# A change to a kernel

A Trainium2 kernel in raw Bass. Each change is traced through the code before it is run; then its result is given, and at the end why.

## The inputs

From the reference program:

~~~python
D_MODEL = 1024
BATCH = 1
SEQ = 512
DEPTH = 2
HEAD_DIM = 64
MLA_HEADS = 8
MLA_NOPE = 64
MLA_ROPE = 32
MLA_V = 64
MLA_Q_LORA = 384
MLA_KV_LORA = 256
ROPE_THETA = 10000.0
SWA_HEADS = 8
SWA_KV_HEADS = 2
SWA_WINDOW = 128
REL_BUCKETS = 32
REL_MAX_DIST = 128
FOX_HEADS = 16
D_FF = 4 * D_MODEL
D_PLE = 256
BLOCK_Q = 128
DN_ALPHA = (2 * DEPTH) ** 0.25
DN_BETA = (8 * DEPTH) ** -0.25
NORM_EPS = 1e-5
NEG_INF = -1e30
N_EVEN = (DEPTH + 1) // 2
N_ODD = DEPTH // 2
EVEN_SPLIT = (MLA_Q_LORA, MLA_KV_LORA, MLA_ROPE, SWA_HEADS * HEAD_DIM,
              SWA_KV_HEADS * HEAD_DIM, SWA_KV_HEADS * HEAD_DIM)
EVEN_IN = MLA_Q_LORA + MLA_KV_LORA + MLA_ROPE + (SWA_HEADS + 2 * SWA_KV_HEADS) * HEAD_DIM
EVEN_MIX = MLA_HEADS * MLA_V + SWA_HEADS * HEAD_DIM
ODD_SPLIT = (FOX_HEADS * HEAD_DIM, FOX_HEADS * HEAD_DIM, FOX_HEADS * HEAD_DIM, FOX_HEADS)
ODD_IN = 3 * FOX_HEADS * HEAD_DIM + FOX_HEADS
ODD_MIX = FOX_HEADS * HEAD_DIM
DEPTH_2 = 1
GLA_HEADS = 4
GLA_DK = 64
def setup_inputs(seed=0):
    out = dict(first_inputs(seed))
    for name, value in second_inputs(seed + 1).items():
        if name != "x":
            out[name + "_2"] = value
    return out
def setup_inputs(seed=0):
    import zlib
    import numpy as np
    out = dict(_drawn_inputs(seed))
    spreads = {}
    factors = {'ev_q_norm': 8.0,
     'ev_kv_norm': 8.0,
     'ev_sinks': 32.602,
     'ple_b_gate': 7.487,
     'b_gate_2': 8.0,
     'gla_norm_g_2': 7.882,
     'norm2_g_2': 4.797,
     'norm_f_g_2': 22.575,
     'rel_bias': 3.003}
    for name, (base, spread) in spreads.items():
        noise = np.random.default_rng([zlib.crc32(name.encode()), seed]).standard_normal(out[name].shape)
        drawn = base * np.exp(spread * noise) if base else spread * noise
        out[name] = __import__('jax').numpy.asarray(drawn.astype(out[name].dtype))
    for name, factor in factors.items():
        out[name] = (out[name] * factor).astype(out[name].dtype)
    return out
~~~

## The kernel

This version passes the check below. Parts that the changes do not touch are left out, as marked.

~~~python
from contextlib import ExitStack
import numpy as np
import concourse.bass as bass
from concourse import mybir
F32 = mybir.dt.float32
F32R = mybir.dt.float32r
ALU = mybir.AluOpType
ACT = mybir.ActivationFunctionType
P = 128
S = 512
T = S // P
D = 1024
KD = D // P
# ... lines 14 to 21 left out
HD = 64
MLA_H, SWA_H, FOX_H = 8, 8, 16
# ... lines 24 to 30 left out
GLA_H, DK, DV, GCH = 4, 64, 128, 64
NCH = S // GCH
RANK = 16
# ... lines 34 to 38 left out
FIRST, CHUNKS = {}, 0
for _name, _n in STAGES:
    FIRST[_name] = CHUNKS
    CHUNKS += _n
CAUSAL_AT = [0, 128, 384, 768]
WINDOW_AT = [0, 128, 384, 640]
CAUSAL_S = [(0, 0), (2, 0), (0, 128), (1, 0)]
WINDOW_S = [(0, 0), (0, 128), (1, 0), (1, 256)]
CAUSAL_ORDER = [(3, 1), (0, 3), (2, 3), (1, 4)]
WINDOW_ORDER = [(0, 2), (1, 2), (2, 4), (3, 4)]
CAUSAL_T = [0, 512, 1024, 896]
WINDOW_T = [0, 256, 512, 768]
# ... lines 51 to 53 left out
FOX0 = 16
def kind_of(h):
    return "mla" if h < MLA_H else "swa" if h < FOX0 else "fox"
def block_order(kind):
    return WINDOW_ORDER if kind == "swa" else CAUSAL_ORDER
def item_slot(h):
    return h % 2 if h < MLA_H else h // 2 % 2
def prob_slots(h):
    return 3 if h < FOX0 else 4
def staged_count(h):
    return 2 * h if h < MLA_H else 2 * (MLA_H + (h - MLA_H) // 2)
# ... lines 65 to 72 stand in the diff
    def __call__(self, instruction):
        self.n += 1
        instruction.then_inc(self.sem, 1)
        self.engine.wait_ge(self.sem, self.n + self.extra)
    def mark(self, instruction):
        self.n += 1
        instruction.then_inc(self.sem, 1)
    def settled(self):
        self.engine.wait_ge(self.sem, self.n + self.extra)
    def stand(self):
        self.n += 1
        self.engine.sem_inc(self.sem, 1)
# ... lines 85 to 95 left out
def program(nc, d, out):
    ctx = ExitStack()
    with ctx:
        def sb(name, shape, dt=F32, at=ctx):
            return at.enter_context(nc.sbuf_tensor(name, shape, dt))
        def sem(name):
            return ctx.enter_context(nc.semaphore(name))
        X = sb("X", [P, T, D])
        XTH = sb("XTH", [P, KD, S], F32R)
        XTL = sb("XTL", [P, KD, S], F32R)
# ... lines 106 to 108 left out
        IDENT = sb("IDENT", [P, P])
# ... lines 110 to 115 left out
        GAINS = sb("GAINS", [P, 7, KD])
        BIASES = sb("BIASES", [P, 4, KD])
        ONE = sb("ONE", [P, 1])
        MV = sb("MV", [P, T, 2])
        STD = sb("STD", [P, T])
        RSTD = sb("RSTD", [P, T])
        MN = sb("MN", [P, 4, T])
        SM = sb("SM", [P, 4, T])
        ES = sb("ES", [P, 4, T])
        NB = sb("NB", [P, 4, T])
        PS = ctx.enter_context(nc.psum_tensor("PS", [P, 8, S], F32))
        PSF = PS[:, :, :].rearrange("p b n -> p (b n)")
# ... lines 128 to 148 left out
        gates.close()
        attend = ExitStack()
        AQH = sb("AQH", [P, 2, S], F32R, at=attend)
# ... lines 152 to 161 stand in the diff
        KM = sb("KM", [P, MLA_H, S], at=first)
        VM = sb("VM", [P, T, 512], at=first)
        QS = sb("QS", [P, T, S], at=first)
        KS = sb("KS", [P, S], at=first)
        VS = sb("VS", [P, T, P], at=first)
        BIAS = sb("BIAS", [P, SWA_H, 2 * P], at=first)
        GAIN = sb("GAIN", [P, 5], at=first)
        SINK = sb("SINK", [P, SWA_H], at=first)
# ... lines 170 to 176 left out
        QF = sb("QF", [P, KD, S], at=second)
        KF = sb("KF", [P, KD, S], at=second)
        VF = sb("VF", [P, T, D], at=second)
# ... lines 180 to 182 left out
        CTOK = sb("CTOK", [P, T, RANK], at=second)
# ... lines 184 to 192 left out
        YN = HT[:, 16:24, :].rearrange("p (t k) n -> p t (k n)", t=T)
# ... lines 194 to 253 left out
        def probs(h):
            return (PB1 if h < FOX0 else PB2)[:, h % prob_slots(h), :]
# ... lines 256 to 258 left out
        chunk_used = sem("chunk_used")
# ... lines 260 to 282 left out
        staged = sem("staged")
        vstaged = sem("values_staged")
        scored = sem("scored")
        masked = sem("masked")
# ... lines 287 to 301 stand in the diff
        gates_z = sem("fgate_z")
        gates_log = sem("fgate_log")
# ... lines 304 to 346 left out
        pool_own = sem("pool_own")
        block = ctx.enter_context(nc.Block())
# ... lines 349 to 362 stand in the diff
                if j >= RAW:
                    sp.wait_ge(lo_split, j - RAW + 1 + RAW * i)
                sp.dma_start(RW[:, j % RAW, :], d["stream"][RAW * i + j]).then_inc(landed[j % RAW], 16)
            for j in range(RAW):
                if j >= 2:
# ... lines 368 to 381 stand in the diff
                sp.dma_start(out[:, t, :], X[:, t, :]).then_inc(out_stored, 16)
            sp.wait_ge(out_stored, 16 * T)
        @block.gpsimd
        def _(pool):
            own = Order(pool, pool_own)
            def cut(i, j):
                pool.wait_ge(landed[j % RAW], 16 * (j // RAW + 1) + 16 * i)
                if j >= WS:
                    pool.wait_ge(chunk_used, j - WS + 1 + RAW * i)
                pool.sem_inc(hi_split, 1)
                pool.tensor_scalar(WH[:, j % WS, :], RW[:, j % RAW, :], 1.0, 1.0,
                                   ALU.mult, ALU.mult).then_inc(hi_split, 1)
                pool.wait_ge(hi_split, 2 * (j + 1) + 2 * RAW * i)
                pool.tensor_tensor(WL[:, j % WS, :], RW[:, j % RAW, :], WH[:, j % WS, :].bitcast(F32),
                                   ALU.subtract).then_inc(lo_split, 1)
# ... lines 397 to 407 stand in the diff
                stage(AKH[0:96, s, :], AKL[0:96, s, :], KM[0:96, h, :], staged)
            def stage_pair(s, q, k):
# ... lines 410 to 416 stand in the diff
            over_chunks(pool, RAW, FIRST["out0"] + WS - 1, cut)
            pool.wait_ge(plain_out, 4)
# ... lines 419 to 422 left out
            stage_values(0, VM[:, :, 0:P])
            for h in range(16):
                if h % 2 == 0 and h >= 6 and h < 14:
                    pool.wait_ge(scored, 4 * (h + 1) if h == 6 else 4 * h)
                    stage_pair(h // 2 % 2 ^ 1, QS[:, (h - 6) // 2, :], KS[:, :])
                elif h < 6:
                    pool.wait_ge(scored, 4 * (h + 1))
                    stage_mla(h + 2)
                if h % 2 == 0 and h >= 2:
                    if h >= 4:
                        pool.wait_ge(o_ready, h - 2)
                    p = h // 2
                    stage_values(p % 2, VM[:, :, p * P:(p + 1) * P] if p < 4 else VS[:, :, :])
            over_chunks(pool, FIRST["out0"] + WS - 1, FIRST["out1"] + WS - 1, cut)
            pool.wait_ge(evac, E_FOX - 2)
# ... lines 438 to 473 stand in the diff
            def mm(o, a, b, start, stop):
                return pe.matmul(o, a, b, start=start, stop=stop)
            def mm3(o, ah, al, bh, bl, start, stop):
                mm(o, ah, bh, start, False)
                mm(o, ah, bl, False, False)
                return mm(o, al, bh, False, stop)
            def chunk(c, r=0, ready=True):
                if ready:
                    pe.wait_ge(lo_split, c + 1 + r)
            def features(c, bank, r=0, new=0, freed=None, steps=None):
                columns, k_tiles = (0, P, 2 * P, 3 * P), KD
                for k in range(k_tiles):
# ... lines 486 to 496 left out
                    if k % 2:
                        x.then_inc(chunk_used, 1)
# ... lines 499 to 518 left out
            def wide(c, r, h, l, first, order=(0, 1, 2, 3), late=None):
                chunk(c, r)
                for t in order:
                    if late and t == order[2]:
                        pe.wait_ge(*late)
                    x = wide_tile(t, c, h, l, first, False)
                x.then_inc(chunk_used, 1)
            def wide_tile(t, c, h, l, first, last):
                ts = slice(t * P, (t + 1) * P)
                for n in range(2):
                    w = slice(UNIT * n, UNIT * (n + 1))
                    x = mm3(PS[:, 2 * t + n, :], h[:, ts], l[:, ts],
                            WH[:, c % WS, w], WL[:, c % WS, w], first, last)
                return x
            def wide_end(c, a, b, parts_ready=None):
                chunk(c)
                for t in (0, 1):
                    wide_tile(t, c, *a, False, False)
                if parts_ready:
                    pe.wait_ge(hs_ready, parts_ready)
                for t in range(T):
                    if t >= 2:
                        wide_tile(t, c, *a, False, False)
                    if t == 0:
                        h, l = b
                        pe.wait_ge(hi_split, 2 * (c + 2))
                        for n in range(2):
                            w = slice(UNIT * n, UNIT * (n + 1))
                            mm(PS[:, n, :], h[:, 0:P], WH[:, (c + 1) % WS, w], False, False)
                            mm(PS[:, n, :], l[:, 0:P], WH[:, (c + 1) % WS, w], False, False)
                        chunk(c + 1)
                        for n in range(2):
                            w = slice(UNIT * n, UNIT * (n + 1))
                            x = mm(PS[:, n, :], h[:, 0:P], WL[:, (c + 1) % WS, w], False, True)
# ... lines 553 to 571 stand in the diff
                    k0 = max(0, i - 1) * P if kind == "swa" else 0
                    n = (i + 1) * P - k0
                    bank, col = (WINDOW_S if kind == "swa" else CAUSAL_S)[i]
                    q = slice(i * P, (i + 1) * P)
                    o = PS[:, bank, col:col + n]
                    x = mm3(o, AQH[rows, s, q], AQL[rows, s, q], AKH[rows, s, k0:k0 + n],
                            AKL[rows, s, k0:k0 + n], True, kind != "fox")
# ... lines 579 to 591 stand in the diff
                    for kb in range(k0, i + 1):
                        o = 3 * S + to[kb] + P * (i - kb)
# ... lines 594 to 627 stand in the diff
                    if kind and t < T - 1:
                        pe.wait_ge(centred, 3 * n + t + 1)
                    elif kind:
# ... lines 631 to 633 left out
                    src = YN[:, t, :] if kind == "rms" else X[:, t, :]
# ... lines 635 to 753 left out
            for n in range(6):
# ... lines 755 to 764 left out
                if n % 2:
                    x.then_inc(chunk_used, 1)
            pe.wait_ge(evac, 4)
            pe.wait_ge(plain_out, 1)
            chunk(FIRST["kn"])
            for k in range(2):
                for m in range(4):
                    w = slice(UNIT * k + P * m, UNIT * k + P * (m + 1))
                    x = mm3(PS[:, m, :], WH[:, FIRST["kn"] % WS, w], WL[:, FIRST["kn"] % WS, w],
                            CTH[:, 3 + k, :], CTL[:, 3 + k, :], k == 0, k == 1)
            x.then_inc(chunk_used, 1)
            pe.wait_ge(evac, 5)
# ... lines 777 to 788 stand in the diff
            block_end(0, "out0", "up0", "down0", 8, 0, 32, 0)
            boundary(1)
            embedding(FIRST["ple0"], 0, 3)
            boundary(2)
            chunk0 = FIRST["fox"]
# ... lines 794 to 824 left out
            pe.wait_ge(evac, 9)
            tokens(chunk0 + 16, 0)
# ... lines 827 to 841 stand in the diff
            boundary(5)
            c = FIRST["gla"]
            features(c, 0, new=7)
            def low_rank(_):
                pe.wait_ge(evac, 13)
                pe.wait_ge(gla_prep, 1)
                for k in range(KD):
                    x = mm3(PS[:, 2, :], TWH[:, k, :], TWL[:, k, :], XTH[:, k, :], XTL[:, k, :],
# ... lines 850 to 868 left out
            def score(t):
# ... lines 870 to 872 left out
                for h in range(GLA_H):
                    rows, p = slice(DK * (h % 2), DK * (h % 2 + 1)), h // 2
# ... lines 875 to 879 left out
            def key_values(t):
# ... lines 881 to 883 left out
                for e in range(2):
                    rows = slice(GCH * e, GCH * (e + 1))
# ... lines 886 to 927 left out
        def _(ve):
            own = Order(ve, ve_own)
            M, A, SUB, MAX, MIN = ALU.mult, ALU.add, ALU.subtract, ALU.max, ALU.min
            def spread(ap, n, at=1):
                shape = list(ap.shape)
                return ap.unsqueeze(at).to_broadcast(shape[:at] + [n] + shape[at:])
# ... lines 934 to 977 left out
            ve.wait_ge(chunk_used, FIRST["uq"])
            ve.tensor_scalar(QS[:, 2:4, :], PS[:, 0:2, :], -HD ** -0.5, None, M)
            ve.tensor_scalar(QS[:, 0:2, :], PS[:, 6:8, :], -HD ** -0.5, None, M).then_inc(evac, 1)
            for f in range(5):
                ve.wait_ge(lat_hi, f + 1)
                ve.scalar_tensor_tensor(CTL[:, f, :], PS[:, 2 + f, :], GAIN[:, f:f + 1],
                                        CTH[:, f, :].bitcast(F32), M, SUB).then_inc(lat_lo, 1)
            for half in range(2):
                ve.wait_ge(chunk_used, FIRST["uq"] + 2 + half)
# ... lines 987 to 993 left out
                own(ve.tensor_tensor(QM[HD:96, hs, :], QM[HD:96, hs, :], ROT[HD:96, :, :], A))
            ve.wait_ge(chunk_used, FIRST["out0"])
            ve.wait_ge(plain_out, 3)
            for n, (hi, lo, src) in enumerate(((AQH, AQL, QM), (AKH, AKL, KM))):
                if n:
                    ve.wait_ge(plain_out, 4)
                own(ve.tensor_copy(hi[0:96, 0, :], src[0:96, 0, :]))
# ... lines 1001 to 1021 stand in the diff
                    bank, col = (WINDOW_S if kind == "swa" else CAUSAL_S)[i]
                    init = 3e38
                    if kind == "mla":
                        other = MASKROW[:, S - n:S]
                    elif kind == "swa":
                        g = swa_head(h)
# ... lines 1028 to 1087 stand in the diff
                layer = kind == "layer"
                def residual(t):
                    if add:
                        if t < T - 1:
                            ve.wait_ge(tile_done, 3 * added[0] + t + 1)
                        else:
                            ve.wait_ge(chunk_used, end)
                        a = ALPHA if layer else 1.0
                        if layer:
                            own(ve.scalar_tensor_tensor(X[:, t, :], X[:, t, :], a, PSF[:, D * t:D * (t + 1)],
                                                        M, A, accum_out=MV[:, t, 0:1]))
                            ve.tensor_scalar(MV[:, t, 0:1], MV[:, t, 0:1], -1.0 / D, None,
                                             M).then_inc(var_ready, 1)
                        else:
                            ve.scalar_tensor_tensor(X[:, t, :], X[:, t, :], a, PSF[:, D * t:D * (t + 1)],
                                                    M, A).then_inc(var_ready, 1)
                def scale(t):
# ... lines 1105 to 1107 left out
                def normed_tile(t):
                    x, scale_t, done = X[:, t, :], RSTD[:, t:t + 1], last_centred if t == T - 1 else centred
                    if layer:
                        ve.tensor_scalar(x, x, MV[:, t, 0:1], scale_t, A, M).then_inc(done, 1)
# ... lines 1112 to 1231 left out
            def pad_parts(hi, lo, src, done):
# ... lines 1233 to 1235 left out
                ve.tensor_tensor(lo[:, :, 0:RANK], src[:, :, :], hi[:, :, 0:RANK].bitcast(F32), SUB).then_inc(done, 1)
# ... lines 1237 to 1239 left out
            ve.wait_ge(chunk_used, c + 4)
            ve.tensor_scalar(QF[:, 0:4, :], PS[:, 0:4, :], -HD ** -0.5, None, M).then_inc(evac, 1)
# ... lines 1242 to 1249 left out
            ve.scalar_tensor_tensor(LF[:, :], LZ[:, :], 0.0, LA[:, :], MIN, SUB).then_inc(gates_log, 1)
            ve.wait_ge(chunk_used, c + 8)
            ve.tensor_scalar(QF[:, 4:8, :], PS[:, 4:8, :], -HD ** -0.5, None, M).then_inc(evac, 1)
            ve.wait_ge(gates_sum, 1)
            ve.tensor_copy(CC_ROWS[:, :], PS[0:RANK, 4, :]).then_inc(gates_rows, 1)
            ve.tensor_copy(CTOK[:, :, :].rearrange("p t h -> p (t h)"), PS[:, 5, 0:T * RANK]).then_inc(gates_rows, 1)
            ve.wait_ge(chunk_used, c + 12)
            ve.tensor_copy(KF[:, 0:4, :], PS[:, 0:4, :]).then_inc(evac, 1)
            ve.wait_ge(chunk_used, c + 16)
            ve.tensor_copy(KF[:, 4:8, :], PS[:, 4:8, :]).then_inc(evac, 1)
# ... lines 1260 to 1283 stand in the diff
            boundary(4, FIRST["ple1"])
            embedding(FIRST["ple1"], 1)
# ... lines 1286 to 1295 left out
            ve.wait_ge(chunk_used, c + 4)
# ... lines 1297 to 1306 left out
            ve.wait_ge(chunk_used, c + 8)
# ... lines 1308 to 1348 left out
            def states(t):
                ve.wait_ge(gla_kv, t + 1)
                for e in range(2):
# ... lines 1352 to 1358 left out
                    for p in range(2):
                        for j in range(2):
                            rows, w = slice(DK * j, DK * (j + 1)), slice(DV * j, DV * (j + 1))
# ... lines 1362 to 1422 left out
        def _(act):
            own = Order(act, act_own)
            F = ACT
# ... lines 1426 to 1440 left out
            for j in range(4):
                w = slice(2 * j, 2 * j + 2)
                act.wait_ge(xs_landed[j], 16)
                act.copy(XTH[:, w, :], XS[:, w, :]).then_inc(xt_hi, 1)
# ... lines 1445 to 1451 left out
            act.activation(CSTD[:, :], CMV[:, :, 1], F.Sqrt, bias=EPS[:, 0:1]).then_inc(lat_std, 1)
            for f in range(5):
                act.wait_ge(lat_turned, f + 1)
                act.activation(CTH[:, f, :], PS[:, 2 + f, :], F.Copy, scale=GAIN[:, f:f + 1]).then_inc(lat_hi, 1)
            for half in range(2):
                b = slice(4 * half, 4 * half + 4)
                act.wait_ge(chunk_used, FIRST["uq"] + 2 + half)
                act.activation(QM[0:HD, b, :], PS[0:HD, b, :], F.Copy, scale=-MLA_SCALE).then_inc(plain_out, 1)
# ... lines 1460 to 1471 stand in the diff
                    p = probs(h)[:, at[i]:at[i + 1]]
                    act.activation(p, p, F.Exp, bias=bias[:, s, i:i + 1], scale=-1.0,
                                   accum_out=SM[:, s, i:i + 1]).then_inc(expd, 1)
# ... lines 1475 to 1512 stand in the diff
                if BOUND[b][1] == "layer":
                    load(G[:, 1, :], d["bias_vecs"][n:n + 1, :].to_broadcast([P, D]), vec_landed)
            def boundary(b):
# ... lines 1516 to 1526 left out
                def copy_out(t, ks=slice(0, KD)):
                    act.wait_ge(x_turned, 4 * b + t + 1)
                    src = PSF[:, D * t:D * (t + 1)].rearrange("p (k n) -> p k n", k=KD)
                    act.copy(YT[:, ks, t * P:(t + 1) * P], src[:, ks, :]).then_inc(yt_copied, 1)
# ... lines 1531 to 1535 left out
                if b < 7:
                    copy_out(T - 2)
                    copy_out(T - 1, slice(0, KD // 2))
                    if kind:
                        act.wait_ge(yt_copied, 5 * b + 4)
                        for k in range(1, KD):
# ... lines 1542 to 1545 left out
                            if layer:
                                x = act.activation(y, y, F.Identity, bias=BIASES[:, n, k:k + 1],
                                                   scale=GAINS[:, n, k:k + 1])
# ... lines 1549 to 1553 left out
            def embedding_inputs(layer, tiles_split):
                act.wait_ge(hs_ready, tiles_split)
                load(ER[:, :, :], d["pt"][layer], gate_landed)
                load(BG[:, :], d["gate_bias"][layer:layer + 1, :].to_broadcast([P, D]), gate_landed)
            def embedding(layer):
                for half in range(2):
# ... lines 1560 to 1566 stand in the diff
            vectors(1)
            embedding_inputs(0, 32)
# ... lines 1569 to 1573 left out
            load(BF[:, :], d["b_forget"].to_broadcast([P, RANK]), fox_landed)
            load(STEPS[:, :], d["steps"], fox_landed)
            act.wait_ge(gates_z, 3)
            own(act.activation(LA[:, :], LA[:, :], F.Exp, scale=-1.0))
# ... lines 1578 to 1594 stand in the diff
            vectors(4)
            embedding_inputs(1, 64)
# ... lines 1597 to 1606 left out
            act.activation(GA[:, :, :], GA[:, :, :], F.Ln, bias=1.0).then_inc(gla_act, 1)
            act.wait_ge(chunk_used, FIRST["gla"] + 12)
            for t in range(T):
                act.activation(GG[:, t, :], PS[:, t, :], F.Silu).then_inc(mix_out, 1)
            act.wait_ge(gla_prep, 5)
            ends = BT[:, :, :].rearrange("p f (n c) -> p f n c", c=GCH)[:, :, :, GCH - 1]
            act.activation(QI[:, :, :], BT[:, :, :], F.Exp).then_inc(gla_act, 1)
            act.activation(DEC[:, :, :], ends, F.Exp)
            act.activation(KI[:, :, :], BT[:, :, :], F.Exp, scale=-1.0).then_inc(gla_act, 1)
            act.activation(KK[:, :, :], KK[:, :, :], F.Exp).then_inc(gla_act, 1)
            def copy_banks(o, chunks):
                act.wait_ge(chunk_used, chunks)
# ... lines 1619 to 1661 left out
def stream_of(i):
# ... lines 1663 to 1665 left out
    pairs = lambda v, ax: np.take(v, [j for p in range(4) for j in (p, p + 4)], axis=ax)
# ... lines 1667 to 1716 left out
def kernel(**inputs):
# ... lines 1718 to 1725 left out
    arrays["xt"] = tiled(i["x"][0].T)
# ... lines 1727 to 1746 left out
    rows = nc.dram_tensor("bias_rows", (P, SWA_H, 3 * P), F32, kind="Internal").ap()
# ... lines 1748 to 1751 left out
    d["gate_rows"] = nc.dram_tensor("gate_rows", (RANK, S), F32, kind="Internal").ap()
# ... lines 1753 to 1756 left out
~~~

## The check

Each version is built for the chip and then run in the instruction-level simulator with its race detector on. The run must end, and the outputs must be finite and agree with the reference within bounds. A version can fail by a data race, a semaphore race, a deadlock, NaN or inf, wrong values, a read of memory that it has not written, or a refusal by the build. The simulator fills memory that was never written with NaN and refuses most reads of bytes that still belong to an earlier tile. The race detector takes semaphore waits and drains, with what follows from them, as order. Queue order serves between TensorE's matmuls and transposes, except in the row-tile case below; on another engine it does not order a compute instruction's write after an earlier compute instruction's read, whatever the distance. It also counts as data races, when nothing orders them, two engines on one PSUM bank and 32-partition quadrant, reads included; two matmuls from different row tiles of one tiling mode into one bank and quadrant; and two Pool instructions in which different Q7 cores both read or both write the same 16 partitions, the cores being counted from each operand's start partition. A wait on an engine's compute instruction covers its earlier compute instructions. Most reads of SBUF or PSUM bytes last written under another tensor's name are refused, padding included.

## Change 1, to the kernel above

~~~diff
--- before.py
+++ after.py
@@ -65,8 +65,6 @@
 def swa_head(h):
     j = (h - MLA_H) // 2
     return j + 4 * (h % 2)
-def out_tile(h):
-    return h // 2 if h < FOX0 else (h - FOX0) // 2
 class Order:
     def __init__(self, engine, sem):
         self.engine, self.sem, self.n, self.extra = engine, sem, 0, 0
@@ -152,10 +150,11 @@
         AQL = sb("AQL", [P, 2, S], F32R, at=attend)
         AKH = sb("AKH", [P, 2, S], F32R, at=attend)
         AKL = sb("AKL", [P, 2, S], F32R, at=attend)
-        AVH = sb("AVH", [P, 2, T, P], F32R, at=attend)
-        AVL = sb("AVL", [P, 2, T, P], F32R, at=attend)
+        AV = sb("AV", [P, 2, T, 2, 2 * HD], F32R, at=attend)
         PTH = sb("PTH", [P, 2, 1280], F32R, at=attend)
         PTL = sb("PTL", [P, 2, 1280], F32R, at=attend)
+        OB = sb("OB", [P, T, HD], at=attend)
+        ON = sb("ON", [P, T, P], at=attend)
         first = ExitStack()
         PB1 = sb("PB1", [P, 3, 1280], at=first)
         QM = sb("QM", [P, MLA_H, S], at=first)
@@ -287,15 +286,15 @@
         sunk = sem("sinks_exp")
         biased = sem("exp_biases")
         expd = sem("exponentials")
-        summed = sem("exp_sums")
-        normed = sem("normalised")
-        last_normed = sem("last_normalised")
         turned = sem("probs_turned")
         pt_hi = sem("probs_hi")
         pt_lo = sem("probs_lo")
         o_ready = sem("head_out")
-        o_hi = sem("head_out_hi")
-        o_lo = sem("head_out_lo")
+        o_part = sem("head_out_part")
+        o_normed = sem("head_out_normalised")
+        o_turned = sem("pair_out_turned")
+        o_hi = sem("pair_out_hi")
+        o_lo = sem("pair_out_lo")
         bc_landed = [sem(f"bc_landed{j}") for j in range(2)]
         gates_logit = sem("fgate_logits")
         gates_ln = sem("fgate_ln")
@@ -349,14 +348,6 @@
         BOUND = [(True, "layer", 0), (True, "layer", 1), (False, None, None), (True, "layer", 2),
                  (True, "layer", 3), (False, "rms", 4), (True, "rms", 5), (True, "rms", 6)]
         Y_BASE = [0, 4, 8, 12, 16, 20, 20, 20]
-        def fox_heads(engine, body):
-            for h in (FOX0, FOX0 + 1):
-                body(h, 0)
-            with engine.Fori(0, 3) as r:
-                for h in range(FOX0 + 2, FOX0 + 6):
-                    body(h, r)
-            for h in (FOX0 + 14, FOX0 + 15):
-                body(h, 0)
         @block.sync
         def _(sp):
             def load(i, j):
@@ -368,14 +359,15 @@
                     sp.wait_ge(xs_landed[j - 2], 16)
                 load(0, j)
             over_chunks(sp, RAW, FIRST["out1"] + RAW, load)
-            def load_row(h, r):
+            def load_row(h):
                 if h == FOX0:
                     sp.wait_ge(rows_stored, 16)
                 if h >= FOX0 + 2:
-                    sp.wait_ge(masked, 4 * (h - 1) + 16 * r)
-                src = d["gate_rows"][bass.ds(h - FOX0 + 4 * r, 1), :].to_broadcast([P, S])
+                    sp.wait_ge(masked, 4 * (h - 1))
+                src = d["gate_rows"][h - FOX0:h - FOX0 + 1, :].to_broadcast([P, S])
                 sp.dma_start(BC[:, h % 2, :], src).then_inc(bc_landed[h % 2], 16)
-            fox_heads(sp, load_row)
+            for h in range(FOX0, FOX0 + FOX_H):
+                load_row(h)
             over_chunks(sp, FIRST["out1"] + RAW, CHUNKS, load)
             for t in range(T):
                 sp.wait_ge(y_ready, Y_BASE[7] + t + 1)
@@ -397,11 +389,6 @@
             def stage(hi, lo, src, done):
                 own(pool.tensor_scalar(hi, src, 1.0, 1.0, ALU.mult, ALU.mult))
                 pool.tensor_tensor(lo, src, hi.bitcast(F32), ALU.subtract).then_inc(done, 1)
-            def stage_looped(hi, lo, src, done):
-                own.stand()
-                own(pool.tensor_tensor(hi, src, ONE[:, 0:1].to_broadcast([P, S]), ALU.mult))
-                own.stand()
-                pool.tensor_tensor(lo, src, hi.bitcast(F32), ALU.subtract).then_inc(done, 1)
             def stage_mla(h):
                 s = h % 2
                 stage(AQH[0:96, s, :], AQL[0:96, s, :], QM[0:96, h, :], staged)
@@ -410,7 +397,7 @@
                 stage(AQH[:, s, :], AQL[:, s, :], q, staged)
                 stage(AKH[:, s, :], AKL[:, s, :], k, staged)
             def stage_values(s, v):
-                stage(AVH[:, s, :, :], AVL[:, s, :, :], v, vstaged)
+                stage(AV[:, s, :, :, 0:HD], AV[:, s, :, :, HD:], v.rearrange("p t (e n) -> p t e n", e=2), vstaged)
             own(pool.memset(ONE[:, :], 1.0))
             for j in range(RAW):
                 cut(0, j)
@@ -438,36 +425,15 @@
             stage_pair(0, QF[:, 0, :], KF[:, 0, :])
             pool.wait_ge(evac, E_FOX)
             stage_values(0, VF[:, :, 0:P])
-            def fox_stage(h, r):
-                if h % 2 == 0 and h < FOX0 + 14:
-                    n = (h + 2 - FOX0) // 2
-                    if h > FOX0:
-                        pool.wait_ge(scored, 4 * h + 16 * r)
-                    s = n % 2
-                    stage_looped(AQH[:, s, :], AQL[:, s, :], QF[:, n + 2 * r, :], staged)
-                    stage_looped(AKH[:, s, :], AKL[:, s, :], KF[:, n + 2 * r, :], staged)
-                if h % 2 == 0 and h > FOX0:
-                    pool.wait_ge(o_ready, h - 2 + 4 * r)
-                    n = (h - FOX0) // 2
-                    s, v = n % 2, VF[:, :, bass.ds(n * P + 2 * P * r, P)]
-                    own.stand()
-                    own(pool.tensor_tensor(AVH[:, s, :, :], v,
-                                           ONE[:, 0:1].unsqueeze(1).to_broadcast([P, T, P]), ALU.mult))
-                    own.stand()
-                    pool.tensor_tensor(AVL[:, s, :, :], v, AVH[:, s, :, :].bitcast(F32),
-                                       ALU.subtract).then_inc(vstaged, 1)
-            for h in (FOX0, FOX0 + 1):
-                fox_stage(h, 0)
-            n1 = own.n
-            with pool.Fori(0, 3) as r:
-                own.extra = 18 * r
-                for h in range(FOX0 + 2, FOX0 + 6):
-                    fox_stage(h, r)
-            own.extra = 0
-            assert own.n == n1 + 18
-            own.n += 36
-            for h in (FOX0 + 14, FOX0 + 15):
-                fox_stage(h, 0)
+            for h in range(FOX0, FOX0 + FOX_H, 2):
+                n = (h - FOX0) // 2
+                if n < 7:
+                    if n:
+                        pool.wait_ge(scored, 4 * h)
+                    stage_pair((n + 1) % 2, QF[:, n + 1, :], KF[:, n + 1, :])
+                if n:
+                    pool.wait_ge(o_ready, h - 2)
+                    stage_values(n % 2, VF[:, :, n * P:(n + 1) * P])
             over_chunks(pool, FIRST["out1"] + WS - 1, CHUNKS, cut)
         @block.tensor
         def _(pe):
@@ -553,19 +519,26 @@
                     else:
                         x = wide_tile(t, c + 1, *b, False, True)
                     x.then_inc(*((tile_done, 1) if t < T - 1 else (chunk_used, 2)))
-            def outward(c, heads):
-                for k in range(KD - 2):
-                    wide(c + k, 0, XTH[:, k, :], XTL[:, k, :], k == 0,
-                         late=(o_lo, heads) if k == 0 else None)
-                wide_end(c + KD - 2, *((XTH[:, k, :], XTL[:, k, :]) for k in (KD - 2, KD - 1)))
-            def qk(h, r):
+            def outward(c, pairs):
+                xt = [(XTH[:, k, :], XTL[:, k, :]) for k in range(KD)]
+                pe.wait_ge(o_lo, pairs - 7)
+                chunk(c)
+                wide_tile(0, c, *xt[0], True, False)
+                turn_out(pairs - 1)
+                wide_tile(1, c, *xt[0], True, False)
+                wide_tile(2, c, *xt[0], True, False)
+                pe.wait_ge(o_lo, pairs)
+                wide_tile(3, c, *xt[0], True, False).then_inc(chunk_used, 1)
+                for k in range(1, KD - 2):
+                    wide(c + k, 0, *xt[k], False)
+                wide_end(c + KD - 2, xt[KD - 2], xt[KD - 1])
+            def qk(h):
                 kind, s = kind_of(h), item_slot(h)
                 if h:
-                    pe.wait_ge(staged, staged_count(h) + (4 * r if h >= FOX0 else 0))
+                    pe.wait_ge(staged, staged_count(h))
+                    pe.wait_ge(masked, 4 * h)
                 else:
                     pe.wait_ge(first_staged, 2)
-                if h:
-                    pe.wait_ge(masked, 4 * h + 16 * r)
                 a = 0 if kind == "mla" else HD * (h % 2)
                 rows = slice(a, a + (96 if kind == "mla" else HD))
                 for i, _ in block_order(kind):
@@ -579,13 +552,11 @@
                     if kind == "fox":
                         x = mm(PS[:, bank, col + n - P:col + n], IDENT_R[:, :], TRI_R[:, :], False, True)
                     x.then_inc(scored, 1)
-            def turn(h, r):
+            def turn(h):
                 window = kind_of(h) == "swa"
-                pe.wait_ge(normed, h + 1 + 4 * r)
-                if not window:
-                    pe.wait_ge(last_normed, (h + 1 if h < MLA_H else h + 1 - SWA_H) + 4 * r)
+                pe.wait_ge(expd, 4 * (h + 1))
                 if h:
-                    pe.wait_ge(pt_lo, h + 4 * r)
+                    pe.wait_ge(pt_lo, h)
                 at, to = (WINDOW_AT, WINDOW_T) if window else (CAUSAL_AT, CAUSAL_T)
                 for i in range(T):
                     k0 = max(0, i - 1) if window else 0
@@ -594,34 +565,42 @@
                         p = at[i] + P * (kb - k0)
                         x = pe.transpose(PSF[:, o:o + P], probs(h)[:, p:p + P], IDENT[:, :])
                 x.then_inc(turned, 1)
-            def pv(h, r):
+            def pv(h):
                 window = kind_of(h) == "swa"
-                s, v, bank = h % 2, h // 2 % 2, 6 + h % 2
-                pe.wait_ge(pt_lo, h + 1 + 4 * r)
-                pe.wait_ge(vstaged, h // 2 + 1 + 2 * r)
+                e, v, bank = h % 2, h // 2 % 2, 6 + h % 2
+                to = WINDOW_T if window else CAUSAL_T
+                pe.wait_ge(pt_lo, h + 1)
+                pe.wait_ge(vstaged, h // 2 + 1)
                 if h >= 2:
-                    pe.wait_ge(o_lo, h - 1 + 4 * r)
-                if window:
-                    for kb in (0, 2, 1, 3):
-                        n = min(2, T - kb) * P
-                        p = slice(WINDOW_T[kb], WINDOW_T[kb] + n)
-                        x = mm3(PS[:, bank, kb * P:kb * P + n], AVH[:, v, kb, :], AVL[:, v, kb, :],
-                                PTH[:, s, p], PTL[:, s, p], kb == 0, kb == 3)
-                else:
-                    for kb in range(T):
-                        n = S - kb * P
-                        p = slice(CAUSAL_T[kb], CAUSAL_T[kb] + n)
-                        x = mm3(PS[:, bank, kb * P:S], AVH[:, v, kb, :], AVL[:, v, kb, :],
-                                PTH[:, s, p], PTL[:, s, p], kb == 0, kb == 3)
+                    pe.wait_ge(o_normed, h - 1)
+                if h % 2 and h >= 3:
+                    pe.wait_ge(o_lo, (h - 1) // 2)
+                for i in range(T):
+                    k0 = max(0, i - 1) if window else 0
+                    for kb in range(k0, i + 1):
+                        p = slice(to[kb] + P * (i - kb), to[kb] + P * (i - kb + 1))
+                        mm(PS[:, bank, i * P:(i + 1) * P], PTH[:, e, p], AV[:, v, kb, e, :], kb == k0, False)
+                    for kb in range(k0, i + 1):
+                        p = slice(to[kb] + P * (i - kb), to[kb] + P * (i - kb + 1))
+                        x = mm(PS[:, bank, i * P:i * P + HD], PTL[:, e, p], AV[:, v, kb, e, 0:HD], False, kb == i)
                 x.then_inc(o_ready, 1)
-            def attend_step(h, r, last):
-                if h + 2 <= last:
-                    qk(h + 2, r)
-                turn(h, r)
-                if h not in (0, FOX0):
-                    pv(h - 1, r)
-                if h == last:
-                    pv(h, r)
+            def turn_out(p):
+                pe.wait_ge(o_normed, 2 * p + 2)
+                for i in range(T):
+                    x = pe.transpose(PS[:, 7, i * P:(i + 1) * P], ON[:, i, :], IDENT[:, :])
+                x.then_inc(o_turned, 1)
+            def attend(h0):
+                qk(h0)
+                qk(h0 + 1)
+                for s in range(17):
+                    if s < 16:
+                        turn(h0 + s)
+                    if s + 2 < 16:
+                        qk(h0 + s + 2)
+                    if s % 2 and s >= 3:
+                        turn_out((h0 + s - 3) // 2)
+                    if s:
+                        pv(h0 + s - 1)
             def boundary(b):
                 add, kind, n = BOUND[b]
                 for t in range(T):
@@ -777,12 +756,9 @@
             pe.wait_ge(plain_out, 2)
             tokens(FIRST["vm"], 4, CTH[:, 3:5, :], CTL[:, 3:5, :], 2)
             pe.wait_ge(plain_out, 4)
-            qk(0, 0)
-            qk(1, 0)
-            for h in range(16):
-                attend_step(h, 0, 15)
+            attend(0)
             def block_end(b, name_out, name_up, name_down, groups, g0, k_tiles, k0):
-                outward(FIRST[name_out], 16 if b == 0 else 32)
+                outward(FIRST[name_out], 8 if b == 0 else 16)
                 boundary(b)
                 hidden(FIRST[name_up], groups, g0, b + 2)
                 down(FIRST[name_down], k_tiles, groups, g0, k0)
@@ -827,15 +803,7 @@
             pe.wait_ge(evac, 10)
             tokens(chunk0 + 20, 4)
             pe.wait_ge(evac, E_FOX - 1)
-            qk(FOX0, 0)
-            qk(FOX0 + 1, 0)
-            for h in (FOX0, FOX0 + 1):
-                attend_step(h, 0, FOX0 + 15)
-            with pe.Fori(0, 3) as r:
-                for h in range(FOX0 + 2, FOX0 + 6):
-                    attend_step(h, r, FOX0 + 15)
-            for h in (FOX0 + 14, FOX0 + 15):
-                attend_step(h, 0, FOX0 + 15)
+            attend(FOX0)
             block_end(3, "out1", "up1", "down1", 8, 8, 32, 32)
             boundary(4)
             embedding(FIRST["ple1"], 1, 6)
@@ -1001,21 +969,12 @@
                 ve.tensor_tensor(lo[0:96, 0, :], src[0:96, 0, :], hi[0:96, 0, :].bitcast(F32),
                                  SUB).then_inc(first_staged, 1)
             ve.tensor_copy(VM[:, :, :], PS[:, 4:8, :]).then_inc(evac, 1)
-            def sums(h, r):
-                kind, s = kind_of(h), h % prob_slots(h)
-                ve.wait_ge(expd, 4 * (h + 1) + 16 * r)
-                if kind == "swa":
-                    ve.wait_ge(sunk, h - 7)
-                    own(ve.tensor_tensor(SM[:, s, :], SM[:, s, :], ES[:, s, :], A))
-                ve.reciprocal(SM[:, s, :], SM[:, s, :]).then_inc(summed, 1)
-            def mask(h, r):
-                kind, s = kind_of(h), h % prob_slots(h)
-                if h >= FOX0 + 4:
-                    ve.wait_ge(turned, h - 3 + 4 * r)
-                elif h >= 3:
-                    ve.wait_ge(turned, min(h - 2, FOX0))
+            def mask(h):
+                kind, s = kind_of(h), h % 4
+                if h >= 3:
+                    ve.wait_ge(turned, h - 3 if h >= FOX0 + 4 else min(h - 2, FOX0))
                 if kind == "fox":
-                    ve.wait_ge(bc_landed[h % 2], 16 * ((h - FOX0) // 2 + 1) + 32 * r)
+                    ve.wait_ge(bc_landed[h % 2], 16 * ((h - FOX0) // 2 + 1))
                 for i, in_bank in block_order(kind):
                     n = min(i + 1, 2) * P if kind == "swa" else (i + 1) * P
                     at = (WINDOW_AT if kind == "swa" else CAUSAL_AT)[i]
@@ -1028,60 +987,56 @@
                         other, init = BIAS[:, g, 2 * P - n:2 * P], NSINK[:, g:g + 1]
                     else:
                         other = BC[:, h % 2, 0:n]
-                    ve.wait_ge(scored, 4 * h + in_bank + 16 * r)
-                    if kind == "fox":
-                        own.stand()
+                    ve.wait_ge(scored, 4 * h + in_bank)
                     x = ve.tensor_tensor_reduce(out=probs(h)[:, at:at + n], in0=PS[:, bank, col:col + n],
                                                 in1=other, scale=1.0, scalar=init, op0=A, op1=MIN,
                                                 accum_out=MN[:, s, i:i + 1])
                     x.then_inc(masked, 1)
-            def exp_bias(h, r):
-                if h >= FOX0:
-                    s = h % prob_slots(h)
-                    ve.wait_ge(masked, 4 * (h + 1) + 16 * r)
-                    cq = CTOK[:, :, bass.ds(h - FOX0 + 4 * r, 1)]
-                    nb, mn = (v[:, s, :].unsqueeze(2) for v in (NB, MN))
-                    own(ve.tensor_tensor(nb, mn, cq, SUB))
-                    ve.tensor_tensor(nb, nb, cq, A).then_inc(biased, 1)
-            def normalise(h, r):
-                kind, s = kind_of(h), h % prob_slots(h)
-                ve.wait_ge(summed, h + 1 + 4 * r)
-                at = (WINDOW_AT + [896]) if kind == "swa" else (CAUSAL_AT + [1280])
-                for i in range(T if kind == "swa" else T - 1):
-                    p = probs(h)[:, at[i]:at[i + 1]]
-                    x = ve.tensor_scalar(p, p, SM[:, s, i:i + 1], None, M)
-                x.then_inc(normed, 1)
-            def probs_lo(h, r):
+            def exp_bias(h):
+                s = h % 4
+                ve.wait_ge(masked, 4 * (h + 1))
+                cq = CTOK[:, :, h - FOX0:h - FOX0 + 1]
+                nb, mn = (v[:, s, :].unsqueeze(2) for v in (NB, MN))
+                own(ve.tensor_tensor(nb, mn, cq, SUB))
+                ve.tensor_tensor(nb, nb, cq, A).then_inc(biased, 1)
+            def probs_lo(h):
                 n = 896 if kind_of(h) == "swa" else 1280
-                ve.wait_ge(pt_hi, h + 1 + 4 * r)
+                ve.wait_ge(pt_hi, h + 1)
                 ve.tensor_tensor(PTL[:, h % 2, 0:n], PSF[:, 3 * S:3 * S + n],
                                  PTH[:, h % 2, 0:n].bitcast(F32), SUB).then_inc(pt_lo, 1)
-            def out_lo(h, r):
-                rows, tile = slice(HD * (h % 2), HD * (h % 2 + 1)), out_tile(h)
-                ve.wait_ge(o_hi, h + 1 + 4 * r)
-                ve.tensor_tensor(XTL[rows, tile + 2 * r, :], PS[rows, 6 + h % 2, :],
-                                 XTH[rows, tile + 2 * r, :].bitcast(F32), SUB).then_inc(o_lo, 1)
-            def attend_step(h, r, last):
-                if h + 2 <= last:
-                    mask(h + 2, r)
-                if h not in (0, 1, FOX0, FOX0 + 1):
-                    out_lo(h - 2, r)
-                if h < last:
-                    sums(h + 1, r)
-                if h + 2 <= last:
-                    exp_bias(h + 2, r)
-                probs_lo(h, r)
-                if h < last:
-                    normalise(h + 1, r)
-                if h == last:
-                    out_lo(h - 1, r)
-                    out_lo(h, r)
-            mask(0, 0)
-            mask(1, 0)
-            sums(0, 0)
-            normalise(0, 0)
-            for h in range(16):
-                attend_step(h, 0, 15)
+            def out_normed(h):
+                e, s = h % 2, h % 4
+                ve.wait_ge(expd, 4 * (h + 1))
+                if kind_of(h) == "swa":
+                    ve.wait_ge(sunk, h - 7)
+                    own(ve.tensor_tensor(SM[:, s, :], SM[:, s, :], ES[:, s, :], A))
+                own.mark(ve.reciprocal(SM[:, s, :], SM[:, s, :]))
+                ve.wait_ge(o_part, h + 1)
+                o = PS[:, 6 + e, :].rearrange("p (t n) -> p t n", t=T)[:, :, 0:HD]
+                own(ve.tensor_tensor(OB[:, :, :], o, OB[:, :, :], A))
+                ve.tensor_tensor(ON[:, :, HD * e:HD * (e + 1)], OB[:, :, :], spread(SM[:, s, :], HD, 2),
+                                 M).then_inc(o_normed, 1)
+            def out_lo(p):
+                ve.wait_ge(o_hi, p + 1)
+                ve.tensor_tensor(XTL[:, p % 8, :], PS[:, 7, :], XTH[:, p % 8, :].bitcast(F32),
+                                 SUB).then_inc(o_lo, 1)
+            def attend(h0):
+                for h in (h0, h0 + 1):
+                    mask(h)
+                    if h0:
+                        exp_bias(h)
+                for s in range(19):
+                    if s % 2 == 0 and s >= 4:
+                        out_lo((h0 + s - 4) // 2)
+                    if 2 <= s < 18:
+                        out_normed(h0 + s - 2)
+                    if s + 2 < 16:
+                        mask(h0 + s + 2)
+                        if h0:
+                            exp_bias(h0 + s + 2)
+                    if s < 16:
+                        probs_lo(h0 + s)
+            attend(0)
             added = [0]
             def boundary(b, end):
                 add, kind, n = BOUND[b]
@@ -1260,24 +1215,7 @@
             for n in range(2):
                 ve.wait_ge(chunk_used, c + 20 + 4 * n)
                 ve.tensor_copy(VF[:, :, UNIT * n:UNIT * (n + 1)], PS[:, 4 * n:4 * n + 4, :]).then_inc(evac, 1)
-            mask(FOX0, 0)
-            mask(FOX0 + 1, 0)
-            exp_bias(FOX0, 0)
-            exp_bias(FOX0 + 1, 0)
-            sums(FOX0, 0)
-            normalise(FOX0, 0)
-            for h in (FOX0, FOX0 + 1):
-                attend_step(h, 0, FOX0 + 15)
-            n = own.n
-            with ve.Fori(0, 3) as r:
-                own.extra = 20 * r
-                for h in range(FOX0 + 2, FOX0 + 6):
-                    attend_step(h, r, FOX0 + 15)
-            own.extra = 0
-            assert own.n - n == 20
-            own.n += 40
-            for h in (FOX0 + 14, FOX0 + 15):
-                attend_step(h, 0, FOX0 + 15)
+            attend(FOX0)
             boundary(3, FIRST["up1"])
             hidden(FIRST["up1"], 8)
             split_hidden(FIRST["down1"], 32)
@@ -1460,12 +1398,12 @@
             act.wait_ge(chunk_used, FIRST["vm"])
             for e in range(2):
                 act.copy(KM[0:HD, e::2, :], PS[HD * e:HD * (e + 1), 0:4, :]).then_inc(plain_out, 1)
-            def exps(h, r):
-                kind, s = kind_of(h), h % prob_slots(h)
+            def exps(h):
+                kind, s = kind_of(h), h % 4
                 at = (WINDOW_AT + [896]) if kind == "swa" else (CAUSAL_AT + [1280])
                 bias = NB if kind == "fox" else MN
                 if kind == "fox":
-                    act.wait_ge(biased, h + 1 - FOX0 + 4 * r)
+                    act.wait_ge(biased, h + 1 - FOX0)
                 for done, (i, _) in enumerate(block_order(kind)):
                     if kind != "fox":
                         act.wait_ge(masked, 4 * h + done + 1)
@@ -1475,38 +1413,34 @@
                 if kind == "swa":
                     g = swa_head(h)
                     act.activation(ES[:, s, :], MN[:, s, :], F.Exp, bias=SINK[:, g:g + 1]).then_inc(sunk, 1)
-            def normalise_last(h, r):
-                if kind_of(h) != "swa":
-                    act.wait_ge(summed, h + 1 + 4 * r)
-                    p = probs(h)[:, CAUSAL_AT[T - 1]:1280]
-                    act.activation(p, p, F.Copy,
-                                   scale=SM[:, h % prob_slots(h), T - 1:T]).then_inc(last_normed, 1)
-            def probs_hi(h, r):
+            def probs_hi(h):
                 n = 896 if kind_of(h) == "swa" else 1280
-                act.wait_ge(turned, h + 1 + 4 * r)
+                act.wait_ge(turned, h + 1)
                 if h >= 2:
-                    act.wait_ge(o_ready, h - 1 + 4 * r)
+                    act.wait_ge(o_ready, h - 1)
                 act.copy(PTH[:, h % 2, 0:n], PSF[:, 3 * S:3 * S + n]).then_inc(pt_hi, 1)
-            def out_hi(h, r):
-                rows, tile = slice(HD * (h % 2), HD * (h % 2 + 1)), out_tile(h)
-                act.wait_ge(o_ready, h + 1 + 4 * r)
-                act.copy(XTH[rows, tile + 2 * r, :], PS[rows, 6 + h % 2, :]).then_inc(o_hi, 1)
-            def attend_step(h, r, last):
-                if h not in (0, 1, FOX0, FOX0 + 1):
-                    out_hi(h - 2, r)
-                probs_hi(h, r)
-                if h + 2 <= last:
-                    exps(h + 2, r)
-                if h < last:
-                    normalise_last(h + 1, r)
-                if h == last:
-                    out_hi(h - 1, r)
-                    out_hi(h, r)
-            exps(0, 0)
-            exps(1, 0)
-            normalise_last(0, 0)
-            for h in range(16):
-                attend_step(h, 0, 15)
+            def out_part(h):
+                act.wait_ge(o_ready, h + 1)
+                if h:
+                    act.wait_ge(o_normed, h)
+                o = PS[:, 6 + h % 2, :].rearrange("p (t n) -> p t n", t=T)[:, :, HD:]
+                act.copy(OB[:, :, :], o).then_inc(o_part, 1)
+            def out_hi(p):
+                act.wait_ge(o_turned, p + 1)
+                act.copy(XTH[:, p % 8, :], PS[:, 7, :]).then_inc(o_hi, 1)
+            def attend(h0):
+                exps(h0)
+                exps(h0 + 1)
+                for s in range(18):
+                    if s >= 2:
+                        out_part(h0 + s - 2)
+                    if s < 16:
+                        probs_hi(h0 + s)
+                    if s + 2 < 16:
+                        exps(h0 + s + 2)
+                    if s % 2 and s >= 3:
+                        out_hi((h0 + s - 3) // 2)
+            attend(0)
             def vectors(b):
                 n = BOUND[b][2]
                 load(G[:, 0, :], d["gain_rows"][n:n + 1, :].to_broadcast([P, D]), vec_landed)
@@ -1560,7 +1494,7 @@
                     for t in range(T):
                         act.wait_ge(emb_z, 8 * layer + 4 * half + t + 1)
                         act.activation(SG[:, t, :], SG[:, t, :], F.Sigmoid).then_inc(emb_sig, 1)
-            act.wait_ge(o_lo, 16)
+            act.wait_ge(o_lo, 8)
             vectors(0)
             boundary(0)
             act.wait_ge(y_ready, 4)
@@ -1578,17 +1512,8 @@
             act.activation(LA[:, :], LA[:, :], F.Ln, bias=1.0).then_inc(gates_ln, 1)
             act.wait_ge(gates_rows, 1)
             act.dma_start(d["gate_rows"], CC_ROWS[:, :]).then_inc(rows_stored, 16)
-            exps(FOX0, 0)
-            exps(FOX0 + 1, 0)
-            normalise_last(FOX0, 0)
-            for h in (FOX0, FOX0 + 1):
-                attend_step(h, 0, FOX0 + 15)
-            with act.Fori(0, 3) as r:
-                for h in range(FOX0 + 2, FOX0 + 6):
-                    attend_step(h, r, FOX0 + 15)
-            for h in (FOX0 + 14, FOX0 + 15):
-                attend_step(h, 0, FOX0 + 15)
-            act.wait_ge(o_lo, 32)
+            attend(FOX0)
+            act.wait_ge(o_lo, 16)
             vectors(3)
             boundary(3)
             act.wait_ge(y_ready, 16)
~~~

### Trace

1. The diff, hunk by hunk.
- `out_tile` goes.
- `AVH`/`AVL` become `AV` [P,2,T,2,128]; `OB` and `ON` are added.
- Semaphores `summed`, `normed`, `last_normed` go; `o_part`, `o_normed`, `o_turned` come.
- `fox_heads` loops are unrolled on all engines; SP `load_row` loses `r`.
- Pool: `stage_looped` and `fox_stage` go; `stage_values` fills `AV`.
- PE: `outward`, `qk`, `turn`, `pv`, new `turn_out`, `attend` (banks 0-7).
- VE: `mask`, `exp_bias`, `out_normed`, `out_lo`, `attend`; statistics slot is `h % 4`.
- ACT: `exps`, `out_part`, `out_hi`, `attend`; the `o_lo` waits become 8 and 16.

2. Space and names. `AVH`+`AVL` took 4+4 KiB per partition and `AV` takes 8 KiB. `OB` adds 1 KiB and `ON` 2 KiB. The total cannot be formed because other allocations are left out. Three semaphores leave and three arrive. The inner `def attend` is local to each engine function, so it does not disturb the outer ExitStack.

3. Pool staging. `v.rearrange("p t (e n) -> p t e n", e=2)` gives [P,4,2,64], matching `AV[:, s, :, :, 0:HD]`: three free dims, partition in dim 0. Both halves are written, so a full 128-column read in `pv` finds them. For n=0 the pair goes to slot 1; for n=2, h=20, `scored` 80 means heads to 19 are scored, freeing slot 1 of pair 1; n=6 stages pair 7. Values: h=20 waits `o_ready` 18, so pair 8 (heads 16, 17) is finished and slot 0 is free. `staged_count(16)` is 24: 14 for MLA, 8 for SWA, 2 for FOX pair 0. Counts agree.

4. SP rows. Head 18 waits `masked` 68, so head 16's mask has read BC slot 0. `bc_landed[0]` for head 30 is 16*8; eight loads land there. Closed.

5. Statistics slots. `mask(h)` writes MN slot h%4, last read by `exps(h-4)`. For h=7, `turned` 5 means turn(4) ran after `expd` 20, so exps(3) and its ES activation are complete. For h=20, `turned` 17 means turn(16) waited `expd` 68. SM: does `exps(h)` overwrite sums that `out_normed(h-4)` still multiplies by? VE step s issues `out_normed(s-2)` before `mask(s+2)`; ACT waits on that mask (or its `biased`), and a wait covers VE's earlier instructions. The probs slots remain three and four, guarded by `turned` as the slot numbers need.

6. `pv` arithmetic. `PTH[:, e, p]` is [key, query], so the output is [query, 128]: columns 0-63 hold hi·hi, 64-127 hold hi·lo. The second loop adds lo·hi into 0-63. For i=3 causal, slices start at 384, 768, 1152, 896, matching where `turn` put them. Does `start` at i=1 damage block 0? The Trainium skill's PSUM page says only the bits of the bank are cleared, not data, and block i-1 is already complete. The final stop covers 64 columns, which has no hardware effect by that page. `out_part` copies the hi·lo half to OB, `out_normed` adds the other half and multiplies by the reciprocal: all three terms are present. `spread(SM[:, s, :], HD, 2)` is [P,4,64].

7. VE order in `out_normed`. The SWA add is waited through `own`. The reciprocal is only marked, but the next `own(...)` waits for `own.n`, which counts it; so the multiply finds both SM and OB settled. SWA waits `sunk` h-7: head 8 needs 1, head 15 needs 8.

8. OB and ON reuse. ACT writes OB for h after `o_normed` h, so head h-1's multiply is over. ON: `out_normed(2)` overwrites columns that `turn_out(0)` reads. Is that ordered? VE step 4 issues `out_lo(0)` first, waiting `o_hi` 1, itself after `o_turned` 1. The last pair: step 18 does `out_lo(7)`, before head 16's write. It closes for every pair.

9. Banks 6 and 7. `pv(3)` waits `o_normed` 2 (head 1 read out) and `o_lo` 1 (pair 0's transpose read by VE, which followed ACT's read). `turn_out(0)` waits `o_normed` 2 before writing bank 7. `pv(2)` in bank 6 waits `o_normed` 1. `pv(17)` waits 16 and `o_lo` 8. ACT's read precedes VE's through `o_part` or `o_hi`. No two engines meet in a bank.

10. Other banks. `turn(h)` writes banks 3, 4, 5 after `pt_lo` h; scores lie in 0-2 with `masked` 4h. turn(0) no longer waits `normed`, but `expd` 4 follows `masked`, which VE issues after the VM copy out of banks 4-7. PTH slots: `o_ready` h-1 frees them, and PTL follows through `pt_hi`.

11. Is there a deadlock in the first trips? PE s=0: turn(0), qk(2). VE s=0: mask(2), probs_lo(0). PE s=1: turn(1), qk(3), pv(0). ACT s=2 out_part(0) needs `o_ready` 1; VE s=2 out_normed(0) needs `o_part` 1. PE s=2: turn(2), qk(4), pv(1). PE s=3: turn(3) needs `pt_lo` 3 from VE s=2; qk(5) needs `masked` 20, also s=2; turn_out(0) needs `o_normed` 2 from VE s=3, fed by ACT s=3 out_part(1) after `o_ready` 2. PE s=4: pv(3) needs `o_lo` 1 from VE s=4, fed by ACT's out_hi(0) at the end of s=3. Pool's stage_mla(4) follows `scored` 12, before qk(4). No cycle.

12. A middle trip and the end. PE s=9: turn(9), qk(11), turn_out(3) with `o_normed` 8 from VE s=9, pv(8). At the end, PE s=15 does turn_out(6), s=16 pv(15); ACT s=17 out_part(15), then out_hi(7); VE s=17 out_normed(15), s=18 out_lo(7).

13. `outward`. It waits `o_lo` 1 (later 9), enough for k=0. Tile 0 uses banks 0-1, whose masks preceded `expd` 64. `turn_out(7)` needs `o_normed` 16. Tiles 1-2 use banks 2-5, read before `pt_lo` 16. Tile 3 uses banks 6-7 after `o_lo` 8, when VE has read bank 7. Pair tiles 1-7 are read only after that wait. `chunk_used` rises once for this chunk, as `wide` does. XTH writes wait on `o_turned`, behind PE's earlier projection reads.

14. Forecast: no printed line leads to a fault. The riskiest new access is the overwrite of `ON` by the next pair's `out_normed`, closed by `out_lo` standing first in the even VE step with its `o_hi` wait. What remains open is the 3 KiB of growth against an unprintable total and the left-out lines. A pass is expected.

Verdict before the run: it passes the check (chance of passing: 80 in 100).

### Result

The version passed the check. It also gave the right result on a Trainium2 chip.

## Why change 1 passed

A near version failed with a data race:

~~~text
PsumBankConflict: PSUM bank conflict (core 0): Activation READ(PS) and the earlier PE WRITE(PS) both use PSUM bank 5, partitions 0-31, and nothing orders them: the earlier instruction is PE instruction #640 and engine Activation is only synchronized with PE instructions through #624.
Prior Instruction I-1347 :  PE Matmult out=[dt.float32@PS_set+2944:[[4096, 128], [1, 128]]] in=[dt.float32@IDENT_set:[[128, 128], [1, 128]], dt.float32@ON_set+384:[[512, 128], [1, 128]]] start_tensor_calc=True stop_tensor_calc=True is_transpose=True tile_size=(128, 128) tile_position=(0, 0)  update:S[pair_out_turned]++1
[cut]
~~~

From that version to this one (the hunks that bear on the fault; 5 others are left out):

~~~diff
--- before.py
+++ after.py
@@ -580,4 +574,6 @@
                 if h >= 2:
                     pe.wait_ge(o_normed, h - 1)
+                if h % 2 and h >= 3:
+                    pe.wait_ge(o_lo, (h - 1) // 2)
                 for i in range(T):
                     k0 = max(0, i - 1) if window else 0
@@ -591,12 +587,6 @@
             def turn_out(p):
                 pe.wait_ge(o_normed, 2 * p + 2)
-                if p:
-                    pe.wait_ge(o_lo, p)
                 for i in range(T):
-                    if p % 8 == 7:
-                        o = PS[:, 2, i * P:(i + 1) * P]
-                    else:
-                        o = PS[:, 2 + 3 * (i // 2), P * (2 + i % 2):P * (3 + i % 2)]
-                    x = pe.transpose(o, ON[:, i, :], IDENT[:, :])
+                    x = pe.transpose(PS[:, 7, i * P:(i + 1) * P], ON[:, i, :], IDENT[:, :])
                 x.then_inc(o_turned, 1)
             def attend(h0):
~~~

The place most easily broken is the PSUM bank for `turn_out`. In the passing version it writes `PS[:, 7, i * P:(i + 1) * P]`, a bank otherwise used in `attend` only by odd heads' `pv`. `turn_out` first waits `o_normed` 2p+2, so ACT's `out_part` and VE's `out_normed` have read that bank. The next odd `pv` waits `o_lo` (h-1)//2, after both engines have read the transpose.

For every pair but the last of each `attend`, the near version sent the halves to banks 2 and 5, columns 256 to 511. `turn` also fills bank 5: its 1280 columns from `3 * S` end at bank 5, column 255. The reported write, `PS_set+2944`, is bank 5, column 384, transpose i=3. The ACT reader is cut from the message; it is likely `probs_hi`, which waits for `turned` and, from head 2 on, for the `o_ready` of an earlier `pv`, while `turn_out` comes later on PE and no wait orders it against that read. The numbers fit an MLA trip: after #624, taken as the last transpose of `turn`, 12 matmuls of `qk` and 4 transposes reach #640.

Disjoint columns do not help. The rule is the check's, and the Trainium skill's PSUM page measures it on trn2: two engines on one bank and quadrant at once collide, whichever bytes they touch. The near version on a chip: not run, as far as is shown.

The trace in hindsight. The forecast was right. Step 9 decided it: `turn_out(0)` waits `o_normed` 2 before bank 7, and `pv(3)` waits `o_lo` 1 before refilling it. Step 10 supplies the other half, with scores in banks 0-2 and turned probabilities in banks 3-5, both clear of bank 7. No step that the verdict rests on is false, but step 5 slips twice: head 3 is MLA, so `exps(3)` has no ES activation, and for FOX heads `MN` is last read by `exp_bias` on VE, while `exps` reads `NB`. Step 14 named the overwrite of `ON` as the riskiest access, while the near run broke at the transpose's bank; step 9 had already closed that. The pass settles the space doubt of steps 2 and 14, since the build accepted the 3 KiB of growth, and shows that the left-out lines hide no failure of this check. Steps 2 and 14 leaned on those lines openly; step 3 leaned on them too, since its 14 MLA stagings include head 1's, whose call is not printed.

To carry over. When a change moves a TensorE output into the free columns of a PSUM bank, list every engine that reads or writes any column of that bank and quadrant and find the wait between each pair. Disjoint columns give no protection.
